# A change to a kernel

A Trainium2 kernel in Tile. Each change is traced through the code before it is run; then its result is given, and at the end why.

## The inputs

From the reference program:

~~~python
D_MODEL = 1024
BATCH = 1
SEQ = 512
DEPTH = 2
MLA_HEADS = 8
QK_NOPE_DIM = 64
QK_ROPE_DIM = 32
QK_HEAD_DIM = QK_NOPE_DIM + QK_ROPE_DIM
V_HEAD_DIM = 64
Q_LORA_RANK = 384
KV_LORA_RANK = 256
ROPE_THETA = 10000.0
Q_BLOCK = 128
RWKV_HEAD_DIM = 64
RWKV_HEADS = 4
RWKV_WIDTH = RWKV_HEADS * RWKV_HEAD_DIM
DECAY_LORA = 64
AAA_LORA = 64
GATE_LORA = 128
MV_LORA = 32
GN_EPS = 64e-5
CONV_WIDTH = 256
CONV_K = 3
D_FF = 4 * D_MODEL
N_BRANCH = 3
NORM_EPS = 1e-6
GATE_COLS = N_BRANCH * D_MODEL
MLA_COLS = Q_LORA_RANK + KV_LORA_RANK + QK_ROPE_DIM
RWKV_COLS = 3 * RWKV_WIDTH + DECAY_LORA + AAA_LORA + GATE_LORA
CONV_COLS = 3 * CONV_WIDTH
IN_COLS = GATE_COLS + MLA_COLS + RWKV_COLS + CONV_COLS
kernel_name = 'hybrid_mla_rwkv7_shortconv_block'
~~~

The reference program's inputs, by name, type and shape:

~~~text
x: float32 [1, 512, 1024]
positions: int32 [1, 512]
attn_norm: float32 [2, 1024]
w_in: float32 [2, 1024, 5536]
mla_q_a_norm: float32 [2, 384]
mla_wq_b: float32 [2, 384, 768]
mla_kv_a_norm: float32 [2, 256]
mla_wkv_b: float32 [2, 256, 1024]
mla_q_norm: float32 [2, 96]
mla_k_norm: float32 [2, 96]
mla_w_o: float32 [2, 512, 1024]
rwkv_mu: float32 [2, 1024]
rwkv_w0: float32 [2, 256]
rwkv_w2: float32 [2, 64, 256]
rwkv_a0: float32 [2, 256]
rwkv_a2: float32 [2, 64, 256]
rwkv_g2: float32 [2, 128, 256]
rwkv_k_k: float32 [2, 256]
rwkv_k_a: float32 [2, 256]
rwkv_r_k: float32 [2, 4, 64]
rwkv_ln_w: float32 [2, 256]
rwkv_ln_b: float32 [2, 256]
rwkv_w_o: float32 [2, 256, 1024]
rwkv_v1: float32 [1, 1024, 32]
rwkv_v_mu: float32 [1, 32]
rwkv_v0: float32 [1, 256]
rwkv_v2: float32 [1, 32, 256]
conv_w: float32 [2, 3, 256]
conv_w_o: float32 [2, 256, 1024]
w_out: float32 [2, 1024, 1024]
mlp_norm: float32 [2, 1024]
w_up: float32 [2, 1024, 4096]
w_down: float32 [2, 4096, 1024]
~~~

## The kernel

This version passes the check below. Parts that the changes do not touch are left out, as marked.

~~~python
import math
import numpy as np
import concourse.bass as bass
from concourse import mybir
F32 = mybir.dt.float32
F32R = mybir.dt.float32r
BF16 = mybir.dt.bfloat16
I32 = mybir.dt.int32
AF = mybir.ActivationFunctionType
ALU = mybir.AluOpType
AX = mybir.AxisListType
PSUM = bass.MemoryType.PSUM
P = 128
T = 512
D = 1024
NL = 2
NB = T // P
KD = D // P
DFF = 4096
RW = 256
C = 64
EPS = 1e-6
GN_EPS = 64e-5
HD = 96
SM_SCALE = HD ** -0.5
DECAY_C = math.exp(-0.5)
FC = {"ss": 9, "pk": 16, "am": (50, 40), "tri0": 6, "tri1": 10, "join0": 22, "join1": 9, "join2": 8, "in1": 9, "py": 2,
      "pS": 6, "pc": 9, "pr": 3, "pg": 6, "end": 8, "k0": 8, "kT": 6, "q0": 38, "q1": 38, "qT": 10,
      "att": [8, 6, 4, 3]}
WARM = 9
RW_ORDER = [6, 2, 0, 4, 3, 1, 5, 7]
WW = 512
def _cols(w):
    k, n = w.shape
    return w.reshape(k // P, P, n).transpose(1, 0, 2).reshape(P, -1)
def _blocks(inp, l):
# ... lines 37 to 44 left out
    first.append(w_in[:, r0 + RW_ORDER[3] * P:r0 + (RW_ORDER[3] + 1) * P])
    for k in range(KD):
        out.append(np.concatenate([f[k * P:(k + 1) * P] for f in first], axis=1))
    out.append(_cols(ex))
# ... lines 49 to 70 left out
    for q in range(4):
# ... lines 72 to 74 left out
        for m in range(8):
            out.append(_cols(inp["w_down"][l][q * 1024:(q + 1) * 1024, m * P:(m + 1) * P]))
    halves = []
    for b in out:
        halves += [b] if b.shape[1] <= WW else [b[:, i:i + WW] for i in range(0, b.shape[1], WW)]
    return halves
PC = {}
_n = 0
# ... lines 83 to 87 left out
NPC = _n
def _params(inp, l):
    a = np.zeros((P, NPC), np.float32)
    def put(name, v):
        v = v.reshape(-1, P).T
        a[:, PC[name]:PC[name] + v.shape[1]] = v
# ... lines 94 to 107 left out
def _small(inp, l):
    a = np.zeros((P, 3 * RW), np.float32)
    a[0:64, 0:RW] = inp["rwkv_w2"][l]
    a[64:128, 0:RW] = inp["rwkv_a2"][l]
    a[:, RW:2 * RW] = inp["rwkv_g2"][l]
    if l > 0:
        a[32:64, 2 * RW:3 * RW] = inp["rwkv_v2"][l - 1]
    return a
def pack(inp):
    inp = {k: np.asarray(v) for k, v in inp.items()}
    sizes, parts = [], []
    for l in range(NL):
        for b in _blocks(inp, l):
            sizes.append(b.shape[1])
            parts.append(np.ascontiguousarray(b).reshape(-1))
    return {
        "w": np.concatenate(parts),
        "wkv": np.ascontiguousarray(inp["mla_wkv_b"].reshape(NL, 2, P, 2, 512).transpose(0, 3, 1, 2, 4)),
        "wq": np.ascontiguousarray(inp["mla_wq_b"].reshape(NL, 3, P, 2, 384).transpose(0, 3, 1, 2, 4)),
# ... lines 127 to 133 left out
def trunk(tc, w, wkv, wq, xin, pos, pp, sm, rg, out, sizes):
    nc = tc.nc
    mm = nc.tensor.matmul
    from contextlib import ExitStack, nullcontext
    es = ExitStack()
    const = es.enter_context(tc.tile_pool(name="const", bufs=1))
    sbl = es.enter_context(tc.tile_pool(name="sbl", bufs=1))
    sb = es.enter_context(tc.tile_pool(name="sb", bufs=1))
    tiny = es.enter_context(tc.tile_pool(name="tiny", bufs=4))
    ps = es.enter_context(tc.tile_pool(name="ps", bufs=1, space=PSUM))
    dram = es.enter_context(tc.tile_pool(name="dram", bufs=1, space=bass.MemoryType.DRAM))
    BUFS = {"xg": 16, "mix": 8, "prep": 10, "am": 1, "ar": 4, "inv": 9, "tok": 2, "raw": 4, "hl": 4, "z": 2,
            "mg": 11, "col": 7, "kql": 4, "g": 2, "a": 2, "b": 2, "c": 2}
    cnt = [0]
    def tl(tag, shape=(P, T), dt=F32, bufs=None):
        cnt[0] += 1
        pool = sbl if tag in ("hi", "lo", "xg", "prep", "mix", "ar", "mg") else sb
        return pool.tile(list(shape), dt, tag=tag, name=f"{tag}_{cnt[0]}", bufs=bufs or BUFS[tag])
    def pt(tag, shape=(P, T)):
        cnt[0] += 1
        return ps.tile(list(shape), F32, tag="ps_" + tag, name=f"p{tag}_{cnt[0]}", bufs=BUFS[tag])
    def tn(n, dt=F32, tag="t16"):
        cnt[0] += 1
        return tiny.tile([P, n], dt, tag=tag, name=f"{tag}_{cnt[0]}", bufs=14)
    V, A, G = nc.vector, nc.scalar, nc.gpsimd
    ident = const.tile([P, P], F32, name="ident")
# ... lines 160 to 162 left out
    ones = const.tile([P, 2], F32, name="ones")
    V.memset(ones, 1.0)
    mhalf = const.tile([P, 1], F32, name="mhalf")
    V.memset(mhalf, -0.5)
    warm = const.tile([P, 2], F32, name="warm")
    A.activation(out=warm, in_=ones, func=AF.Exp)
    ppt = [const.tile([P, NPC], F32, name=f"pp{l}") for l in range(NL)]
# ... lines 170 to 172 left out
        mm(pwarm, ident, ident, start=True, stop=True)
# ... lines 174 to 176 left out
    def chain(mms):
        for i, (dst, a, b) in enumerate(mms):
            ins = mm(dst, a, b, start=(i == 0), stop=(i == len(mms) - 1))
            if i:
                tc.keep_in_program_order(ins)
    def weights():
        return ahead.pop(0) if ahead else load_weights()
    def load_weights(pieces=1):
# ... lines 185 to 190 left out
        for q in range(pieces):
            c = slice(q * n // pieces, (q + 1) * n // pieces)
            nc.sync.dma_start(out=raw[:, c], in_=w[off:off + n * P].rearrange("(p n) -> p n", p=P)[:, c])
            A.copy(hi[:, c], raw[:, c])
            V.tensor_tensor(out=lo[:, c], in0=raw[:, c], in1=hi[:, c], op=ALU.subtract)
        return hi, lo
    def weights_by(gains):
        i, off = wpos
        wpos[0], wpos[1] = i + 1, off + WW * P
        raw = tl("raw", (P, WW))
        nc.sync.dma_start(out=raw, in_=w[off:off + WW * P].rearrange("(p n) -> p n", p=P))
        wx = tl("inv").rearrange("p (k n) -> p k n", n=C)
        V.tensor_tensor(out=wx, in0=raw.rearrange("p (k n) -> p k n", n=C), in1=gains.unsqueeze(2).to_broadcast([P, KD, C]),
                        op=ALU.mult)
        return wx
    def load_kq(src):
        n = src.shape[1]
        raw = tl("raw", (P, WW))[:, 0:n]
        nc.sync.dma_start(out=raw, in_=src)
        hi = tl("prep", (P, T), F32R)[:, 0:n]
        lo = tl("kql", (P, 520), F32R)[:, 0:n]
        A.copy(hi, raw)
        V.tensor_tensor(out=lo, in0=raw, in1=hi, op=ALU.subtract)
        return hi, lo
    def gemm_steps(dst, wb, acts, off=0, step=P):
        n = len(acts)
        for k, (ah, al) in enumerate(acts):
            if wb is None:
                if k % 4 == 0:
                    hi, lo = weights()
                c0 = (k % 4) * P
            else:
                hi, lo = wb
                c0 = off + k * step
            mm(dst, hi[:, c0:c0 + P], ah, start=(k == 0), stop=False)
            yield
            mm(dst, hi[:, c0:c0 + P], al, start=False, stop=False)
            yield
            mm(dst, lo[:, c0:c0 + P], ah, start=False, stop=(k == n - 1))
            yield
    def run(steps, between=None):
        for i, _ in enumerate(steps):
            if between is not None and i % 2:
                next(between, None)
    def gemm(*args):
        run(gemm_steps(*args))
    last_split = []
    def split(tag, src, scale=None, tag_lo=None):
        hi = tl(tag, (P, T), F32R)
        lo = tl(tag_lo or tag, (P, T), F32R)
        if scale is None:
            A.copy(hi, src)
            V.tensor_tensor(out=lo, in0=src, in1=hi, op=ALU.subtract)
        else:
            last_split[:] = [
                A.activation(out=hi, in_=src, func=AF.Copy, scale=scale),
                V.scalar_tensor_tensor(out=lo, in0=src, scalar=scale, in1=hi, op0=ALU.mult, op1=ALU.subtract)]
        return hi, lo
    def places(m, tag):
        if tag is None:
            return tuple(tl("mix" if m < 4 else "prep", (P, T), F32R) for _ in range(2))
        if m < 4:
            both = tl("ar", (P, 2, T), F32R)
            return both[:, 0], both[:, 1]
        return tuple(tl(tag, (P, T), F32R) for _ in range(2))
    def split_into(hl, src):
        A.copy(hl[0], src)
        V.tensor_tensor(out=hl[1], in0=src, in1=hl[0], op=ALU.subtract)
    def rsqrt(v, n):
        y = tn(n)
        G.tensor_tensor(out=y, in0=v, in1=mhalf.to_broadcast([P, n]), op=ALU.pow)
        return y
    def token_ssq_steps(p4, acc):
        for b in range(NB):
            mm(p4[:, b:b + 1], acc[:, b * P:(b + 1) * P], ones[:, 0:1], start=(b == 0), stop=(b == NB - 1))
        yield
    def mean_rsqrt(p4, n, width):
        v = tn(width)
        V.tensor_scalar(out=v, in0=p4, scalar1=1.0 / n, scalar2=EPS, op0=ALU.mult, op1=ALU.add)
        return rsqrt(v, width)
    def spread(rs, dst, pst):
        pb = pt(pst)
        for b in range(NB):
            e = tl("tok", (P, 4, C)).rearrange("p a b -> p (a b)")[:, 0:P]
            V.tensor_copy(e, rs[:, b:b + 1].to_broadcast([P, P]))
            nc.tensor.transpose(pb[:, b * P:(b + 1) * P], e, ident)
        A.copy(dst, pb)
    def norm_in(xt, gcol):
        return [split("xg", xt[:, k], gcol[:, k:k + 1]) for k in range(KD)]
    def norm_scale(xt, squared, behind=None):
        acc = None
        for k in range(KD):
            s = tl("inv")
            with tc.issue_after(behind.ins) if behind else nullcontext():
                A.activation(out=s, in_=xt[:, k], func=AF.Square)
            if acc is None:
                acc = s
            else:
                n_ = tl("inv")
                V.tensor_tensor(out=n_, in0=acc, in1=s, op=ALU.add)
                acc = n_
        dst = tl("rstd", bufs=1)
        spread_at = []
        def steps():
            p4 = pt("c", (P, NB))
            for _ in token_ssq_steps(p4, acc):
                yield
            rs = mean_rsqrt(p4, D, NB)
            if squared:
                r2 = tn(NB)
                V.tensor_tensor(out=r2, in0=rs, in1=rs, op=ALU.mult)
                rs = r2
            spread_at.append(lambda: spread(rs, dst, "c"))
        return dst, steps(), lambda: spread_at[0]()
    xd = dram.tile([P, KD * T], F32, name="x_spill")
    zd = [dram.tile([P, KD * T], F32, name=f"z_spill{l}") for l in range(NL)]
    vd = dram.tile([P, 2 * T], F32, name="v_spill")
    xsrc = xin
    xt = tl("am", (P, KD, T))
    for k in range(KD):
        nc.sync.dma_start(out=xt[:, k], in_=xin[:, k * T:(k + 1) * T])
        if k < 4:
            ahead.append(load_weights(2 if k < 2 else 1))
    xg0 = norm_in(xt, ppt[0][:, PC["attn"]:PC["attn"] + 8])
    identb = const.tile([P, P], BF16, name="identb")
    V.tensor_copy(identb, ident)
    headsel = const.tile([P, 2], F32, name="headsel")
    V.memset(headsel, 0.0)
    V.memset(headsel[0:64, 0:1], 1.0)
    V.memset(headsel[64:128, 1:2], 1.0)
    bones = const.tile([P, P], F32, name="bones")
    V.memset(bones, 0.0)
    V.memset(bones[0:64, 0:64], 1.0)
    V.memset(bones[64:128, 64:128], 1.0)
    tmpa = sb.tile([P, T], F32, tag="inv", name="tmpa", bufs=BUFS["inv"])
    tmpb = sb.tile([P, T], F32, tag="inv", name="tmpb", bufs=BUFS["inv"])
    amask = const.tile([P, 2, 2, C], BF16, name="amask")
    for k_, op_ in enumerate((ALU.is_gt, ALU.is_ge)):
        m_ = tmpa[:, k_ * P:(k_ + 1) * P]
        V.tensor_copy(m_, bones)
        G.affine_select(out=m_, in_=m_, compare_op=op_, fill=0.0, base=0, pattern=[[1, P]], channel_multiplier=-1)
        for p_ in range(2):
            V.tensor_tensor(out=amask[:, p_, (p_ + k_ + 1) % 2], in0=m_[:, 0:C], in1=m_[:, C:P], op=ALU.add)
    x0 = const.tile([P, 16, 32], BF16, name="x0")
    id32 = tmpa[:, 0:32]
    V.tensor_reduce(out=id32, in_=ident.rearrange("p (q c) -> p c q", q=4), axis=AX.X, op=ALU.add)
    V.tensor_copy(tmpb.rearrange("p (j u) -> p j u", u=16), id32.unsqueeze(2).to_broadcast([P, 32, 16]))
    V.transpose(tmpa, tmpb)
    V.tensor_copy(x0.rearrange("p a b -> p (a b)"), tmpa)
    smask = const.tile([P, T], BF16, name="smask")
    V.memset(smask, 1.0)
    V.memset(smask.rearrange("p (c t) -> p c t", t=C)[:, :, 0:1], 0.0)
    cmask = const.tile([P, P], BF16, name="cmask")
    V.memset(cmask, 0.0)
    G.affine_select(out=cmask, in_=cmask, compare_op=ALU.is_ge, fill=-1e30, base=0,
                    pattern=[[-1, P]], channel_multiplier=1)
    pos_i = const.tile([P, NB], I32, name="pos_i")
    nc.sync.dma_start(out=pos_i, in_=pos)
    pos_f = const.tile([P, NB], F32, name="pos_f")
    V.tensor_copy(pos_f, pos_i)
    freq = const.tile([P, 16], F32, name="freq")
    fr = np.float32(10000.0) ** (-(np.arange(16, dtype=np.float32) * np.float32(2.0) / np.float32(32)))
    for i in range(16):
        G.memset(freq[:, i:i + 1], float(fr[i]))
    NR = NB * 16
    ang = tl("z")[:, 0:NB * 16].rearrange("p (a b) -> p a b", b=16)
    V.tensor_tensor(out=ang, in0=pos_f.unsqueeze(2).to_broadcast([P, NB, 16]),
                    in1=freq.unsqueeze(1).to_broadcast([P, NB, 16]), op=ALU.mult)
    af = ang.rearrange("p a b -> p (a b)")
    def rounded(dst, src):
        ti = tl("prep", (P, T), I32)[:, 0:NR]
        V.tensor_copy(ti, src)
        V.tensor_copy(dst, ti)
    two_pi = 2.0 * math.pi
    parts, rest = [], two_pi
    for _ in range(4):
        e = math.floor(math.log2(rest)) - 11
        c_ = math.floor(rest / 2.0 ** e) * 2.0 ** e
        parts.append(c_)
        rest -= c_
    nh, nl, ta, r_ = (tl("prep")[:, 0:NR] for i in range(4))
    V.tensor_scalar(out=ta, in0=af, scalar1=1.0 / (two_pi * 4096), scalar2=None, op0=ALU.mult)
    rounded(nh, ta)
    V.tensor_scalar(out=nh, in0=nh, scalar1=4096.0, scalar2=None, op0=ALU.mult)
    V.scalar_tensor_tensor(out=ta, in0=nh, scalar=-parts[0], in1=af, op0=ALU.mult, op1=ALU.add)
    V.scalar_tensor_tensor(out=ta, in0=nh, scalar=-parts[1], in1=ta, op0=ALU.mult, op1=ALU.add)
    V.tensor_scalar(out=ta, in0=ta, scalar1=1.0 / two_pi, scalar2=None, op0=ALU.mult)
    rounded(nl, ta)
    cur = af
    for c_ in parts:
        for n_ in (nh, nl):
            V.scalar_tensor_tensor(out=r_, in0=n_, scalar=-c_, in1=cur, op0=ALU.mult, op1=ALU.add)
            cur = r_
    V.tensor_scalar(out=ta, in0=r_, scalar1=math.pi, scalar2=-two_pi, op0=ALU.is_gt, op1=ALU.mult)
    V.tensor_tensor(out=r_, in0=r_, in1=ta, op=ALU.add)
    V.tensor_scalar(out=ta, in0=r_, scalar1=-math.pi, scalar2=two_pi, op0=ALU.is_lt, op1=ALU.mult)
    V.tensor_tensor(out=r_, in0=r_, in1=ta, op=ALU.add)
    V.tensor_scalar(out=r_, in0=r_, scalar1=3.1415925, scalar2=-3.1415925, op0=ALU.min, op1=ALU.max)
    cos = const.tile([P, NB, 16], F32, name="cos")
    sin = const.tile([P, NB, 16], F32, name="sin")
    halfpi = const.tile([P, 1], F32, name="halfpi")
    V.memset(halfpi, math.pi / 2)
    V.tensor_scalar(out=ta, in0=r_, scalar1=-1.0, scalar2=None, op0=ALU.mult)
    V.tensor_tensor(out=ta, in0=ta, in1=r_, op=ALU.max)
    A.activation(out=sin.rearrange("p a b -> p (a b)"), in_=r_, func=AF.Sin)
    A.activation(out=cos.rearrange("p a b -> p (a b)"), in_=ta, func=AF.Sin, scale=-1.0, bias=halfpi)
    rgt = []
    drv = []
    for l in range(NL):
        a = ppt[l]
        if l:
            nc.sync.dma_start(out=a, in_=pp[l])
        c_ = const.tile([P, 64], F32, name=f"rg{l}")
        nc.sync.dma_start(out=c_, in_=rg[l, 0].partition_broadcast(P))
        rgt.append(c_)
        d_ = const.tile([P, 13], F32, name=f"drv{l}")
        for k_, n_ in enumerate(("w0", "a0", "v0", "k_a")):
            V.tensor_scalar(out=d_[:, 2 * k_:2 * k_ + 2], in0=a[:, PC[n_]:PC[n_] + 2], scalar1=0.5,
                            scalar2=None, op0=ALU.mult)
        V.tensor_scalar(out=d_[:, 8:10], in0=d_[:, 6:8], scalar1=-1.0, scalar2=1.0,
                        op0=ALU.mult, op1=ALU.add)
        V.tensor_scalar(out=d_[:, 11:13], in0=a[:, PC["k_k"]:PC["k_k"] + 2], scalar1=-1.0, scalar2=None, op0=ALU.mult)
        V.memset(d_[:, 10:11], 1.0)
        V.scalar_tensor_tensor(out=d_[0:64, 10:11], in0=a[0:64, PC["qn"]:PC["qn"] + 1], scalar=SM_SCALE,
                               in1=a[0:64, PC["kn"]:PC["kn"] + 1], op0=ALU.mult, op1=ALU.mult)
        V.tensor_scalar(out=c_[:, 0:32], in0=c_[:, 0:32], scalar1=SM_SCALE, scalar2=None, op0=ALU.mult)
        drv.append(d_)
    es.enter_context(tc.manual_schedule(engines={mybir.EngineType.PE}))
    for l in range(NL):
        pr, dv, rgl = ppt[l], drv[l], rgt[l]
        def pcol(name, k=0, n=1):
            return pr[:, PC[name] + k:PC[name] + k + n]
        xg = norm_in(xt, pr[:, PC["attn"]:PC["attn"] + 8]) if l else xg0
        rstd, normed_steps, normed_spread = norm_scale(xt, False, None if l else last_split[0])
        mixed = {}
        def shifted(c, mu, dst):
            p0, p1 = dst.start_partition(), dst.start_partition() + dst.shape[0]
            G.tensor_tensor(out=dst, in0=c[p0:p1, 0:T], in1=c[p0:p1, 1:T + 1], op=ALU.subtract)
            V.scalar_tensor_tensor(out=dst, in0=dst, scalar=mu, in1=c[p0:p1, 1:T + 1],
                                   op0=ALU.mult, op1=ALU.add)
        def rwkv_gemm(pst="g", between=None):
            pg = pt(pst)
            run(gemm_steps(pg, None, xg), between)
            return pg
        def rwkv_cols(t, pg):
            c = tl("col", (P, T + 1))
            V.memset(c[:, 0:1], 0.0)
            with tc.high_priority():
                V.tensor_tensor(out=c[:, 1:T + 1], in0=pg, in1=rstd, op=ALU.mult)
            m_ = tl("mix")
            shifted(c, pcol("mu", t), m_)
            mixed[t] = m_
        pgs = [pt(pst) for pst in ("g", "g", "a", "b")]
        for k, (ah, al) in enumerate(xg):
            hi, lo = weights()
            for t, pg in enumerate(pgs):
                c = slice(t * P, (t + 1) * P)
                mm(pg, hi[:, c], ah, start=(k == 0), stop=False)
                mm(pg, hi[:, c], al, start=False, stop=False)
                mm(pg, lo[:, c], ah, start=False, stop=(k == KD - 1))
        for _ in normed_steps:
            pass
        sl = tl("sm", (P, 3 * RW), bufs=1)
        nc.sync.dma_start(out=sl, in_=sm[l])
        halves = (slice(0, C), slice(C, P))
        wx = weights_by(pr[:, PC["attn"]:PC["attn"] + 8])
        pe = pt("a")
        for k in range(KD):
            i = k % 2
            mm(pe[halves[i]], wx[:, k], xt[:, k], start=(k < 2), stop=(k >= KD - 2))
        pgs.append(pt("b"))
        for i, _ in enumerate(gemm_steps(pgs[4], None, xg)):
            if i == 8:
                normed_spread()
        for t in RW_ORDER[:3]:
            rwkv_cols(t, pgs.pop(0))
        odd = tl("inv")
        A.copy(odd[0:64], pe[64:128])
        ext = tl("ext", (P, T + 1), bufs=1)
        V.memset(ext[0:64, 0:1], 0.0)
        V.tensor_tensor(out=ext[0:64, 1:T + 1], in0=pe[0:64], in1=odd[0:64], op=ALU.add)
        V.tensor_tensor(out=ext[0:64, 1:T + 1], in0=ext[0:64, 1:T + 1], in1=rstd[0:64], op=ALU.mult)
        rwkv_cols(RW_ORDER[3], pgs[0])
        rwkv_cols(RW_ORDER[4], pgs[1])
        for t in RW_ORDER[5:]:
            rwkv_cols(t, rwkv_gemm())
        craw, mg, oc = [], [], []
        ob = []
        def evacuated(pg, c):
            with tc.high_priority():
                V.tensor_tensor(out=c, in0=pg, in1=rstd, op=ALU.mult)
            return c
        def gate_steps(z):
            pz = pt("g")
            yield from gemm_steps(pz, None, xg)
            with tc.high_priority():
                V.tensor_tensor(out=z, in0=pz, in1=rstd, op=ALU.mult)
                A.activation(out=z, in_=z, func=AF.Tanh, scale=0.5)
        def branch_steps(z, wb, acts, off, step, dst):
            po = pt("g")
            yield from gemm_steps(po, wb, acts, off, step)
            with tc.high_priority():
                V.scalar_tensor_tensor(out=dst, in0=z, scalar=1.0, in1=po, op0=ALU.add, op1=ALU.mult)
        def independent():
            for t in range(5):
                pg = pt("g")
                yield from gemm_steps(pg, None, xg)
                craw.append(evacuated(pg, tl("col", (P, T + 1))[:, 0:T]))
            for j in range(2):
                cols = []
                for _ in range(3):
                    pg = pt("g")
                    yield from gemm_steps(pg, None, xg)
                    cols.append(evacuated(pg, tl("mg")))
                    if len(cols) == 2:
                        u = tl("kql", (P, 520))[:, 0:T + 2]
                        G.memset(u[:, 0:2], 0.0)
                        G.tensor_tensor(out=u[:, 2:T + 2], in0=cols[0], in1=cols[1], op=ALU.mult)
                y_ = tl("mg")
                V.tensor_scalar(out=y_, in0=u[:, 0:T], scalar1=pcol("conv", j), scalar2=None, op0=ALU.mult)
                V.scalar_tensor_tensor(out=y_, in0=u[:, 1:T + 1], scalar=pcol("conv", 2 + j), in1=y_, op0=ALU.mult, op1=ALU.add)
                V.scalar_tensor_tensor(out=y_, in0=u[:, 2:T + 2], scalar=pcol("conv", 4 + j), in1=y_, op0=ALU.mult, op1=ALU.add)
                G.tensor_tensor(out=y_, in0=y_, in1=cols[2], op=ALU.mult)
                hi = tl("mg", (P, T), F32R)
                lo = tl("mg", (P, T), F32R)
                A.copy(hi, y_)
                G.tensor_tensor(out=lo, in0=y_, in1=hi, op=ALU.subtract)
                oc.append((hi, lo))
            for m in range(8):
                z = tl("z")
                yield from gate_steps(z)
                nc.sync.dma_start(out=zd[l][:, m * T:(m + 1) * T], in_=z)
            for m in range(8):
                if m % 2 == 0:
                    wb = weights()
                z = tl("z")
                yield from gate_steps(z)
                mg.append(tl("mg"))
                yield from branch_steps(z, wb, oc, (m % 2) * P, 256, mg[m])
            for m in range(8):
                if m % 2 == 0:
                    wb = weights()
                z = tl("z")
                yield from gate_steps(z)
                yield from branch_steps(z, wb, ob, (m % 2) * P, 256, z)
                G.tensor_tensor(out=mg[m], in0=mg[m], in1=z, op=ALU.add)
        others = independent()
        def fill(n):
            for _ in range(n):
                next(others, None)
        TW = tl("prep")
        xwa = mixed[6]
        A.activation(out=TW[0:64], in_=xwa[0:64], func=AF.Tanh)
        rt = [mixed[0], mixed[1]]
        kt = [mixed[2], mixed[3]]
        vt = [mixed[4], mixed[5]]
        if l > 0:
            xv = tl("prep")
            shifted(ext, pr[32:64, PC["v_mu"]:PC["v_mu"] + 1], xv[32:64])
        AR, BK, bon = [], [], []
        eC = const.tile([P, 2, 8], F32, name=f"eC{l}")
        def bct(t_):
            return t_.rearrange("p (b c t) -> p b c t", b=NB, t=C)
        pss = pt("c", (P, NB, 2, 2))
        sqs = []
        for j in range(2):
            sq = tl("inv")
            A.activation(out=sq, in_=kt[j], func=AF.Square, scale=pcol("k_k", j))
            sqs.append(sq)
        fill(FC["ss"])
        for j, sq in enumerate(sqs):
            for b in range(NB):
                mm(pss[:, b, j, :], sq[:, b * P:(b + 1) * P], headsel, start=True, stop=True)
        vss = tn(16)
        V.tensor_scalar(out=vss, in0=pss.rearrange("p a b c -> p (a b c)"), scalar1=1e-24, scalar2=None, op0=ALU.max)
        rs16v = rsqrt(vss, 16).rearrange("p (b j h) -> p b j h", b=NB, j=2)
        lws, as_ = [], []
        for j in range(2):
            pw, pa = pt("a"), pt("b")
            mm(pw, sl[0:64, j * P:(j + 1) * P], TW[0:64], start=True, stop=True)
            mm(pa, sl[64:128, j * P:(j + 1) * P], xwa[64:128], start=True, stop=True)
            lw = tl("prep")
            A.activation(out=lw, in_=pw, func=AF.Tanh, scale=0.5, bias=dv[:, j:j + 1])
            a_ = tl("prep")
            A.activation(out=a_, in_=pa, func=AF.Tanh, scale=0.5, bias=dv[:, 2 + j:3 + j])
            lws.append(lw)
            as_.append(a_)
        vg = []
        if l > 0:
            for j in range(2):
                pv = pt("a")
                mm(pv, sl[32:64, 2 * RW + j * P:2 * RW + (j + 1) * P], xv[32:64], start=True, stop=True)
                s_ = tl("prep")
                A.activation(out=s_, in_=pv, func=AF.Tanh, scale=0.5, bias=dv[:, 4 + j:5 + j])
                vg.append(s_)
        AM = tl("am", (P, 4, NB, 2, P))
        for j in range(2):
            lw, a_ = lws[j], as_[j]
            V.tensor_scalar(out=lw, in0=lw, scalar1=-DECAY_C / 2, scalar2=-DECAY_C / 2, op0=ALU.mult, op1=ALU.add)
            W_ = tl("prep")
            V.tensor_tensor_scan(out=W_, data0=smask, data1=lw, initial=0.0, op0=ALU.mult, op1=ALU.add)
            k2 = tl("prep")
            A.activation(out=k2, in_=a_, func=AF.Identity, scale=dv[:, 6 + j:7 + j], bias=dv[:, 8 + j:9 + j])
            V.tensor_tensor(out=k2, in0=k2, in1=kt[j], op=ALU.mult)
            A.activation(out=a_, in_=a_, func=AF.Copy, scale=-0.5, bias=-0.5)
            eW = tl("kql", (P, 520)).rearrange("p (c t) -> p c t", t=C + 1)
            V.memset(eW[:, :, 0:1], 1.0)
            A.activation(out=eW[:, :, 1:C + 1], in_=W_.rearrange("p (c t) -> p c t", t=C), func=AF.Exp)
            eN = W_
            A.activation(out=eN, in_=W_, func=AF.Exp, scale=-1.0)
            A.copy(eC[:, j, :], eW[:, :, C])
            ex = tl("prep").rearrange("p (b h c) -> p b h c", b=NB, h=2)
            A.copy(ex, rs16v[:, :, j, :].unsqueeze(3).to_broadcast([P, NB, 2, C]))
            fill(FC["pk"])
            pk = pt("c")
            for b in range(NB):
                nc.tensor.transpose(pk[:, b * P:(b + 1) * P], ex[:, b].rearrange("p h c -> p (h c)"), ident)
            kk = tl("prep")
            V.scalar_tensor_tensor(out=kk, in0=kt[j], scalar=dv[:, 11 + j:12 + j], in1=pk, op0=ALU.mult, op1=ALU.mult)
            ar = tl("ar", (P, NB, 4, C))
            bk = tl("ar", (P, NB, 4, C))
            with tc.high_priority():
                V.tensor_tensor(out=ar[:, :, 1:3], in0=bct(kk), in1=eW[:, :, 0:C].rearrange("p (b c) t -> p b c t", b=NB),
                                op=ALU.mult)
                V.tensor_tensor(out=ar[:, :, 0:4:3], in0=bct(rt[j]),
                                in1=eW[:, :, 1:C + 1].rearrange("p (b c) t -> p b c t", b=NB), op=ALU.mult)
                V.tensor_tensor(out=kk, in0=kk, in1=a_, op=ALU.mult)
                V.tensor_tensor(out=bk[:, :, 1:3], in0=bct(kk), in1=bct(eN), op=ALU.mult)
                V.tensor_tensor(out=bk[:, :, 0:4:3], in0=bct(k2), in1=bct(eN), op=ALU.mult)
            AR.append(ar)
            BK.append(bk)
            fill(FC["am"][j])
            for bb in range(2):
                pqs = [pt("ab"[hp], (P, 2, 2, P)) for hp in range(2)]
                for b2 in range(2):
                    for p in range(2):
                        b = 2 * bb + b2
                        for hp in range(2):
                            hs = slice(hp * C, hp * C + C)
                            mm(pqs[hp][:, b2, p], bk[hs, b, 2 * p:2 * p + 2].rearrange("k s t -> k (s t)"),
                               ar[hs, b, 2 * p:2 * p + 2].rearrange("k s t -> k (s t)"), start=True, stop=True)
                for hp in range(2):
                    V.tensor_tensor(out=AM[:, 2 * j + hp, 2 * bb:2 * bb + 2], in0=pqs[hp],
                                    in1=amask.rearrange("p a b c -> p a (b c)").unsqueeze(1).to_broadcast([P, 2, 2, P]),
                                    op=ALU.mult)
            if l > 0:
                s_ = vg[j]
                vf = tl("prep")
                nc.sync.dma_start(out=vf, in_=vd[:, j * T:(j + 1) * T])
                V.tensor_scalar(out=s_, in0=s_, scalar1=0.5, scalar2=0.5, op0=ALU.mult, op1=ALU.add)
                V.tensor_tensor(out=vf, in0=vf, in1=vt[j], op=ALU.subtract)
                V.tensor_tensor(out=vf, in0=vf, in1=s_, op=ALU.mult)
                V.tensor_tensor(out=vt[j], in0=vt[j], in1=vf, op=ALU.add)
            else:
                nc.sync.dma_start(out=vd[:, j * T:(j + 1) * T], in_=vt[j])
            V.scalar_tensor_tensor(out=k2, in0=rt[j], scalar=pcol("r_k", j), in1=k2, op0=ALU.mult, op1=ALU.mult)
            pb = pt("c")
            mm(pb, bones, k2, start=True, stop=True)
            bo = tl("mix")
            V.tensor_tensor(out=bo, in0=pb, in1=vt[j], op=ALU.mult)
            bon.append(bo)
        AMu = AM.rearrange("p h b c t -> p (h b) c t")
        At = []
        for s_ in range(2):
            dg = tl("inv")
            d4 = dg.rearrange("p (t d u) -> p d u t", t=16, d=2)
            for q in range(4):
                qs, c2 = slice(32 * q, 32 * q + 32), q // 2
                c0 = c2 * C + (q % 2) * 32 + s_ * 16
                (V.tensor_copy if q % 2 else A.copy)(
                    d4[qs], AMu[qs, :, 1 - c2, c0:c0 + 16].unsqueeze(1).to_broadcast([32, 2, 16, 16]))
            at = tl("inv")
            V.transpose(at, dg)
            V.memset(at[:, s_ * 16:s_ * 16 + 15 * 33 + 1:33], 1.0)
            At.append(at.rearrange("p (t i) -> p t i", i=32))
        Xs = tl("inv", (P, 16, 32))
        V.tensor_copy(Xs, x0)
        while len(craw) < 5:
            fill(1)
        sums = []
        for t0, t1 in ((0, 2), (2, 5)):
            acc = None
            for t in range(t0, t1):
                s = tl("inv")
                A.activation(out=s, in_=craw[t], func=AF.Square)
                if acc is not None:
# ... lines 677 to 679 left out
        for t in range(1, 32):
# ... lines 681 to 686 left out
            if t == 16:
                for i, acc in enumerate(sums):
                    sums[i] = pt("c", (P, NB))
                    for _ in token_ssq_steps(sums[i], acc):
                        pass
        xj = tl("inv")
        V.transpose(xj, Xs.rearrange("p a b -> p (a b)"))
        Xh = tl("inv", (P, 16, 32))
        A.copy(Xh, xj.rearrange("p (j u) -> p u j", u=16))
        Zf = [tl("prep").rearrange("p (u t) -> p u t", t=C) for _ in range(2)]
        for j in range(2):
# ... lines 698 to 712 left out
        for c2, up_ in enumerate(ups):
            (V.tensor_copy if c2 else A.copy)(T1[up_], pT1[c2][up_])
        fill(FC["join1"])
        pZ = [pt("ab"[c2], (P, 16, 32)) for c2 in range(2)]
# ... lines 717 to 720 left out
        for j in range(2):
            for c2, lo_ in enumerate(los):
                (V.tensor_copy if c2 else A.copy)(Zf[j][lo_, :, 32:64], pZ[c2][lo_, 8 * j:8 * j + 8])
        fill(FC["join2"])
        hss = [slice(h * C, (h + 1) * C) for h in range(4)]
        jss = [slice(j * P, (j + 1) * P) for j in range(2)]
        halves = (slice(0, C), slice(C, P))
        yt = [tl("mix") for _ in range(2)]
        def chunk_inputs(b):
            bkts = []
            for p in range(2):
# ... lines 732 to 734 left out
                bkt = tl("bkt", (P, RW), bufs=3)
                A.copy(bkt, pq)
                bkts.append(bkt)
            pv = pt("c", (P, RW))
# ... lines 739 to 741 left out
            for p in range(2):
                A.copy(uvs[p][halves[p]], pv[halves[p]])
            yield
            prs = [pt("b", (P, RW)) for _ in range(2)]
            for h, hs in enumerate(hss):
                for p in range(2):
                    mm(prs[p][halves[1 - p], hs], AM[halves[p], h, b, p, halves[1 - p]], uvs[p][halves[p], hs],
                       start=True, stop=True)
            for p in range(2):
                rv = tl("rv", (P, RW), bufs=2)
                A.copy(rv[halves[1 - p]], prs[p][halves[1 - p]])
                ready.append((bkts[p], uvs[p], rv))
            yield
        def chunk_outputs(c, uv, R_, yb):
            p, b = c % 2, c // 2
            yr = halves[p]
            py = pt("c", (P, RW))
            for h, hs in enumerate(hss):
                mm(py[yr, hs], AM[:, h, b, p, yr], uv[:, hs], start=True, stop=True)
            yf = yb.rearrange("p h c -> p (h c)")
            if c:
                V.tensor_tensor(out=yf[yr], in0=py[yr], in1=R_[yr], op=ALU.add)
            else:
                A.copy(yf[yr], py[yr])
        def group_norm(yb):
            mn = tn(4)
            V.tensor_reduce(out=mn, in_=yb, axis=AX.X, op=ALU.add)
            V.tensor_scalar(out=mn, in0=mn, scalar1=-1.0 / C, scalar2=None, op0=ALU.mult)
            V.tensor_tensor(out=yb, in0=yb, in1=mn.unsqueeze(2).to_broadcast([P, 4, C]), op=ALU.add)
            sq = tl("tok", (P, 4, C))
            A.activation(out=sq, in_=yb, func=AF.Square)
            vr = tn(4)
            V.tensor_reduce(out=vr, in_=sq, axis=AX.X, op=ALU.add)
            V.tensor_scalar(out=vr, in0=vr, scalar1=1.0 / C, scalar2=GN_EPS, op0=ALU.mult, op1=ALU.add)
            rs = rsqrt(vr, 4)
            V.tensor_tensor(out=yb, in0=yb, in1=rs.unsqueeze(2).to_broadcast([P, 4, C]), op=ALU.mult)
        def feature_major(b, yb):
            pq = pt("c", (P, 2, P))
            for j in range(2):
                nc.tensor.transpose(pq[:, j], yb[:, 2 * j:2 * j + 2].rearrange("p h c -> p (h c)"), ident)
            for j in range(2):
                V.tensor_scalar(out=yt[j][:, b * P:(b + 1) * P], in0=pq[:, j],
                                scalar1=pcol("ln_w", j), scalar2=pcol("ln_b", j), op0=ALU.mult, op1=ALU.add)
        codes = []
        def code_split(t):
            gcol = pcol("kva", t) if t < 2 else pcol("qa", t - 2)
            hi = tl("prep", (P, T), F32R)
            A.activation(out=hi, in_=craw[t], func=AF.Copy, scale=gcol)
            lo = tl("col", (P, T + 1), F32R)[:, 0:T]
            V.scalar_tensor_tensor(out=lo, in0=craw[t], scalar=gcol, in1=hi, op0=ALU.mult, op1=ALU.subtract)
            codes.append((hi, lo))
# ... lines 793 to 798 left out
        for c in range(8):
            b, p = c // 2, c % 2
            rr, yr = halves[1 - p], halves[p]
            bkt, uv, rv = ready.pop(0)
            if c:
# ... lines 804 to 806 left out
                R_ = tl("rr", (P, RW), bufs=2)
                V.tensor_tensor(out=R_[rr], in0=pc[rr], in1=rv[rr], op=ALU.add)
                A.copy(R_[yr], pc[yr])
                fill(FC["py"])
                chunk_outputs(*last)
# ... lines 812 to 814 left out
            else:
                R_ = rv
# ... lines 817 to 844 left out
            S = Sn
# ... lines 846 to 852 left out
        def rope(dst, src, c3, s3, n):
            t1 = tl("ta", (P, 4, 16), bufs=2)
            t2 = tl("ta", (P, 4, 16), bufs=2)
            x1, x2 = src[:, :, 0:16], src[:, :, 16:32]
            V.tensor_tensor(out=t1[:, 0:n], in0=x1, in1=c3, op=ALU.mult)
            G.tensor_tensor(out=t2[:, 0:n], in0=x2, in1=s3, op=ALU.mult)
            V.tensor_tensor(out=dst[:, :, 0:16], in0=t1[:, 0:n], in1=t2[:, 0:n], op=ALU.subtract)
            t1 = tl("ta", (P, 4, 16), bufs=2)
            t2 = tl("ta", (P, 4, 16), bufs=2)
            V.tensor_tensor(out=t1[:, 0:n], in0=x1, in1=s3, op=ALU.mult)
            G.tensor_tensor(out=t2[:, 0:n], in0=x2, in1=c3, op=ALU.mult)
            V.tensor_tensor(out=dst[:, :, 16:32], in0=t1[:, 0:n], in1=t2[:, 0:n], op=ALU.add)
        def shared_key():
            pq = pt("c", (P, NB, 32))
            for b in range(NB):
                nc.tensor.transpose(pq[:, b], ext[0:32, 1 + b * P:1 + (b + 1) * P], ident[0:32, 0:32])
            kpe = tl("tok", (P, 4, C))[:, :, 0:32]
            V.tensor_copy(kpe, pq)
# ... lines 871 to 880 left out
        def heads_ssq(src, w, ss):
            for h in range(4):
                jk = tl("tok", (P, 4, C))
                A.activation(out=jk.rearrange("p h c -> p (h c)")[:, 0:w], in_=src[:, h, 0:w], func=AF.Square,
                             accum_out=ss[:, h:h + 1])
        def k_products(hf):
# ... lines 887 to 889 left out
            for b in range(NB):
# ... lines 891 to 899 left out
                A.activation(out=Vm[hf][b // 2][:, b % 2], in_=pk4[:, :, C:2 * C], func=AF.Copy, scale=rs_kv[:, b:b + 1])
                kf = tl("inv")[:, 0:4 * HD].rearrange("p (h c) -> p h c", c=HD)
                V.tensor_scalar(out=kf[:, :, 0:C], in0=pk4[:, :, 0:C], scalar1=rs_kv[:, b:b + 1], scalar2=None, op0=ALU.mult)
                heads_ssq(kf, C, ss[:, 4 * b:4 * b + 4])
# ... lines 904 to 907 left out
        def k_finish(hf, kfs, rk):
            kT.append([tl("ar", (P, 2, T)) for _ in range(2)] if hf == 0 else [kq1[:, 0:2], kq1[:, 2:4]])
            for b in range(NB):
# ... lines 911 to 919 left out
                for i in range(2):
                    A.copy(kT[hf][i][0:HD, :, blk], pq[0:HD, 2 * i:2 * i + 2])
        def q_products(hf):
            wqs = [load_kq(wq[l, hf, kc]) for kc in range(3)]
            ss, qfs = tn(16), []
            for b in range(NB):
                blk = slice(b * P, (b + 1) * P)
                pk = pt("ab"[b % 2], (P, 384))
                for kc in range(3):
# ... lines 929 to 932 left out
                    mm(pk, cl[:, blk], whi, start=False, stop=(kc == 2))
                qf = tl("inv")[:, 0:4 * HD].rearrange("p (h c) -> p h c", c=HD)
                V.tensor_scalar(out=qf.rearrange("p h c -> p (h c)"), in0=pk, scalar1=rs_q[:, b:b + 1], scalar2=None, op0=ALU.mult)
                heads_ssq(qf, HD, ss[:, 4 * b:4 * b + 4])
# ... lines 937 to 963 left out
        A.activation(out=sg, in_=mixed[7], func=AF.Tanh, scale=0.5)
        V.tensor_scalar(out=sg, in0=sg, scalar1=0.5, scalar2=0.5, op0=ALU.mult, op1=ALU.add)
# ... lines 966 to 970 left out
        for j in range(2):
# ... lines 972 to 975 left out
            hi = tl("mix", (P, T), F32R)
            A.copy(hi, yt[j])
            lo = tl("col", (P, T + 1), F32R)[:, 0:T] if j else tl("mix", (P, T), F32R)
            V.tensor_tensor(out=lo, in0=yt[j], in1=hi, op=ALU.subtract)
# ... lines 980 to 988 left out
        def scores(hf, b, h):
# ... lines 990 to 996 left out
            V.tensor_reduce(out=nm[:, h:h + 1], in_=psc[:, 0:n], axis=AX.X, op=ALU.max, negate=True)
            pe = tl("inv")
            A.activation(out=pe[:, 0:n], in_=psc[:, 0:n], func=AF.Exp, bias=nm[:, h:h + 1], accum_out=rsum[:, h:h + 1])
            rec = tn(1)
            V.reciprocal(rec, rsum[:, h:h + 1])
            V.tensor_scalar(out=pe[:, 0:n], in0=pe[:, 0:n], scalar1=rec, scalar2=None, op0=ALU.mult)
            return pe
        def transposed(pe, b, h):
            n = (b + 1) * P
            pq = pt("b")
            for kb in range(b + 1):
                nc.tensor.transpose(pq[:, kb * P:(kb + 1) * P], pe[:, kb * P:(kb + 1) * P], ident)
            pT = tl("inv")
            (V.tensor_copy if h % 2 else A.copy)(pT[:, 0:n], pq[:, 0:n])
            return pT
        def values(hf, b, pT):
            blk = slice(b * P, (b + 1) * P)
            po = pt("c", (P, 2, P))
            for f in range(2):
                for kb in range(b + 1):
                    for i in range(2):
                        mm(po[halves[i], f], Vm[hf][kb // 2][:, kb % 2, 2 * f + i], pT[2 * f + i][:, kb * P:(kb + 1) * P],
                           start=(kb == 0), stop=(kb == b))
            for f in range(2):
                hi, lo = oa[2 * hf + f]
                A.copy(hi[:, blk], po[:, f])
                V.tensor_tensor(out=lo[:, blk], in0=po[:, f], in1=hi[:, blk], op=ALU.subtract)
        units = [(hf, b, h) for hf in range(2) for b in range(NB) for h in range(4)]
# ... lines 1025 to 1038 left out
        for m in range(8):
            wb = weights()
            z = tl("inv")
            nc.sync.dma_start(out=z, in_=zd[l][:, m * T:(m + 1) * T])
            run(branch_steps(z, wb, oa, 0, P, z))
            merged.append(places(m, "mix"))
            with tc.high_priority() if m > 5 else nullcontext():
                (V if m > 5 else G).tensor_tensor(out=mg[m], in0=mg[m], in1=z, op=ALU.add)
                split_into(merged[m], mg[m])
        xt = tl("am", (P, KD, T))
        for i in range(2):
            nc.sync.dma_start(out=xt[:, 4 * i:4 * i + 4].rearrange("p a t -> p (a t)"),
                              in_=xsrc[:, i * 4 * T:(i + 1) * 4 * T])
        for m in range(8):
            pg = pt("g")
            gemm(pg, None, merged)
            xm = xt[:, m]
            V.scalar_tensor_tensor(out=xm, in0=pg, scalar=0.5, in1=xm, op0=ALU.mult, op1=ALU.add)
        h2 = norm_in(xt, pr[:, PC["mlp"]:PC["mlp"] + 8])
        rstd2, h2_steps, h2_spread = norm_scale(xt, True)
        ptags = ["g", "a", "b", "c"]
        pi = 0
        for q in range(4):
            us = []
            for m in range(8):
# ... lines 1064 to 1066 left out
                if (q, m) == (0, 2):
                    h2_spread()
                rl = tl("inv")
                A.activation(out=rl, in_=pu, func=AF.Relu)
                V.tensor_tensor(out=rl, in0=pu, in1=rl, op=ALU.mult)
                us.append(places(m, "mg") if q % 2 else places(m, None))
                split_into(us[m], rl)
            for m in range(8):
                pd = pt(ptags[pi % 4])
                pi += 1
                gemm(pd, None, us)
                d_ = tl("inv")
                V.tensor_tensor(out=d_, in0=pd, in1=rstd2, op=ALU.mult)
                xm = xt[:, m]
                V.tensor_tensor(out=xm, in0=xm, in1=d_, op=ALU.add)
                if q == 3:
# ... lines 1083 to 1086 left out
def kernel(**inputs):
# ... lines 1088 to 1093 left out
    for name, a in packed.items():
        arrays[f"in_{name}_dram"] = a
        args.append(nc.dram_tensor(f"in_{name}_dram", a.shape, mybir.dt.from_np(a.dtype), kind="ExternalInput").ap())
    args.append(nc.dram_tensor("out_0_dram", (P, KD * T), F32, kind="ExternalOutput").ap())
# ... lines 1098 to 1100 left out
    got = np.asarray(r.results[0]["out_0_dram"])
    return np.ascontiguousarray(got.reshape(P, KD, T).transpose(2, 1, 0).reshape(1, T, D))
~~~

## The check

Each version is built for the chip and then run in the instruction-level simulator with its race detector on. The run must end, and the outputs must be finite and agree with the reference within bounds. A version can fail by a data race, a semaphore race, a deadlock, NaN or inf, wrong values, a read of memory that it has not written, or a refusal by the build. The simulator fills memory that was never written with NaN and refuses most reads of bytes that still belong to an earlier tile. Tile gives a tile its slot at its first write; tiles of one tag take their slots in the order in which the code first writes them, while other ready work may be reordered; a deadlock over slots is found when the kernel is built.

## Change 1, to the kernel above

~~~diff
--- before.py
+++ after.py
@@ -455,21 +455,24 @@
         halves = (slice(0, C), slice(C, P))
         wx = weights_by(pr[:, PC["attn"]:PC["attn"] + 8])
         pe = pt("a")
+        parts = 2 if l else 4
+        w_ = P // parts
         for k in range(KD):
-            i = k % 2
-            mm(pe[halves[i]], wx[:, k], xt[:, k], start=(k < 2), stop=(k >= KD - 2))
+            i = k % parts
+            mm(pe[i * w_:(i + 1) * w_], wx[:, k, 0:w_], xt[:, k], start=(k < parts), stop=(k >= KD - parts))
         pgs.append(pt("b"))
         for i, _ in enumerate(gemm_steps(pgs[4], None, xg)):
             if i == 8:
                 normed_spread()
         for t in RW_ORDER[:3]:
             rwkv_cols(t, pgs.pop(0))
-        odd = tl("inv")
-        A.copy(odd[0:64], pe[64:128])
         ext = tl("ext", (P, T + 1), bufs=1)
         V.memset(ext[0:64, 0:1], 0.0)
-        V.tensor_tensor(out=ext[0:64, 1:T + 1], in0=pe[0:64], in1=odd[0:64], op=ALU.add)
-        V.tensor_tensor(out=ext[0:64, 1:T + 1], in0=ext[0:64, 1:T + 1], in1=rstd[0:64], op=ALU.mult)
+        for i in range(1, parts):
+            odd = tl("inv")
+            A.copy(odd[0:w_], pe[i * w_:(i + 1) * w_])
+            V.tensor_tensor(out=ext[0:w_, 1:T + 1], in0=ext[0:w_, 1:T + 1] if i > 1 else pe[0:w_], in1=odd[0:w_], op=ALU.add)
+        V.tensor_tensor(out=ext[0:w_, 1:T + 1], in0=ext[0:w_, 1:T + 1], in1=rstd[0:w_], op=ALU.mult)
         rwkv_cols(RW_ORDER[3], pgs[0])
         rwkv_cols(RW_ORDER[4], pgs[1])
         for t in RW_ORDER[5:]:
~~~

### Trace

1. The hunk, line by line.
 - `parts = 2 if l else 4` and `w_ = P // parts` are two new Python assignments. Layer 0 gets 4 parts of 32, layer 1 gets 2 parts of 64.
 - The matmul now writes `pe[i * w_:(i + 1) * w_]` (tag `ps_a`, one bank) from `wx[:, k, 0:w_]`, with start on `k < parts` and stop on `k >= KD - parts`.
 - The single `odd` tile is removed. `ext` and its memset now precede the copies.
 - A loop over `range(1, parts)` takes one `inv` tile per trip, copies a slice of `pe` into it and adds it into `ext[0:w_, 1:T + 1]`.
 - The scaling by `rstd` now covers `0:w_`.

2. Layer 1 by hand: `parts` = 2, `w_` = 64. The destinations are `pe[0:64]` and `pe[64:128]`, the weights are `wx[:, k, 0:64]` (all C columns), start holds for k = 0, 1 and stop for k = 6, 7. The add loop has one trip, i = 1: `odd[0:64]` from `pe[64:128]`, then `ext[0:64]` = `pe[0:64] + odd[0:64]`. These are the removed lines with the memset moved ahead of the copy. The memset writes column 0 only and the add writes columns 1 to 512, so the two do not overlap.

3. Layer 0 matmuls: `w_` = 32.
 - k = 0 goes to `pe[0:32]`, start.
 - k = 1 goes to 32:64, k = 2 to 64:96 and k = 3 to 96:128, each with start.
 - k = 4 returns to 0:32 with start False and stop True, and k = 7 ends 96:128.
 Each quadrant thus gets exactly two products: (0,4), (1,5), (2,6), (3,7). All eight contraction tiles appear once.

4. Does one group's start clear another's bits? All four groups share a bank and are open together. The Trainium skill's PSUM page gives the cleared region as the whole bank times the 32-partition quadrants the matmul writes. M = 32 from 0, 32, 64 or 96 is exactly one quadrant. The start at k = 3 touches only 96:128, so the bits set at k = 0 survive until k = 4 accumulates. PE order is held by `tc.manual_schedule(engines={mybir.EngineType.PE})`. The groups do not disturb each other.

5. Is the operand form legal? The stationary operand is [128, 32], unit step, fp32. The moving operand is `xt[:, k]`, [128, 512] fp32, and the output is 512 fp32 columns in one bank. The skill's TensorE page lists output start partitions 0/32/64/96 as column tiles and asks that a 32-wide output sit at `32j:32j+32`, which all four do. The same page calls quadrant 3 of the `xbus_sel` table unsupported, but it also reports a 4×4 packing of 16 tiles, so column tile 96 is usable. Both operands start at partition 0 with K = 128, so there is one row tile, and the hazard of different row tiles in one bank does not arise. A builder limit specific to fp32 at column 96 is not shown by any printed line.

6. Layer 0 adds.
 - i = 1: `odd[0:32]` from `pe[32:64]`, then `ext[0:32, 1:]` = `pe[0:32] + odd`.
 - i = 2: `odd` from `pe[64:96]`, then `ext += odd`.
 - i = 3: `odd` from `pe[96:128]`, then `ext += odd`.
 `in0` is `pe` only for i = 1, so `ext` is never read before its first write over those columns. The result is the sum of four quadrants, that is the full K = 1024 product. The in-place add has identical input and output ranges, so each element is read where it is written.

7. Engine rules. ScalarE reads PSUM at partitions 32, 64 and 96 and writes SBUF at 0, fp32 throughout. The printed code already moves 64:128 to 0:64 this way, and these starts are quadrant boundaries. VectorE has one PSUM input for i = 1. For i = 2, 3 it has two SBUF inputs, both starting at partition 0, so the different-quadrant hang condition is absent. The `rstd[0:w_]` multiply also starts both inputs in quadrant 0.

8. Can the two engines collide on the bank? The ScalarE copy for i = 2 has no data link to the VectorE add for i = 1, which reads `pe[0:32]`. The accesses are to quadrants 2 and 0, and the PSUM page measures different quadrants of one bank as clean. Tile also orders same-bank accesses of two engines within a tensor. The reads after matmuls get their waits from the tracked accesses to `pe`.

9. Who reads `ext[32:64, 1:]` in layer 0, now unwritten? The readers shown are `shifted(ext, ..., xv[32:64])`, under `if l > 0`, and the transpose in `shared_key` of `ext[0:32, ...]`. `shifted` takes its rows from `dst`, here 32:64, and only runs in layer 1, where all 64 rows are written. `vg` and the `sl[32:64, ...]` matmul are also under `if l > 0`. Part of `shared_key` is left out; the printed part needs rows 0:32 only.

10. Are columns 0:32 of the weights the right ones? Output row r comes from column r of `wx[:, k]`, and before the change rows 0:32 of `ext` came from columns 0:32. `wx` is [P, 8, 64] in both layers and `weights_by` still advances `wpos` by `WW * P`, so the weight stream stays aligned whatever `_blocks` packs into the second half.

11. Slots. `inv` has 9. In layer 0 `wx` holds one until k = 7, the squares and sums of `norm_scale` end with `token_ssq_steps`, and three `odd` tiles come in turn, each freed by its own add. None of those adds waits on a later matmul. `ps_a` has 2: one for `pgs[2]` and one for `pe`, freed by the third copy before `pw` needs a slot. `ext` has one buffer, and layer 1's memset waits for layer 0's transposes, which PE issued long before. No cycle forms. No tile grows.

12. Do these names shadow something live? `parts` earlier holds the 2π pieces, consumed by `for c_ in parts` before the layer loop; no printed closure reads it. `w_` differs from `w` and `W_`. `i` is rebound by the following loops before use. This closes on the printed lines.

13. Rounding: four fp32 partial sums instead of two change only the association of the sum, far below a bound that the F32R splits already meet. The riskiest new access is the matmul into `pe[96:128]` beside three open groups; it closes on the per-quadrant clear and the four legal column tiles. The remaining doubt is an unseen builder limit on that tile or an unseen reader of `ext[32:64]` in layer 0. The forecast is that the version passes.

Verdict before the run: it passes the check (chance of passing: 86 in 100).

### Result

The version passed the check. It also gave the right result on a Trainium2 chip.

## Why change 1 passed

A near version read memory that it had not written, or went out of bounds:

~~~text
RuntimeError: Attempt to read data for sbuf tensor ext_95_538 (id: 116) accessed memory that's partially uninitialized
~~~

From that version to this one:

~~~diff
--- before.py
+++ after.py
@@ -473,5 +473,5 @@
             A.copy(odd[0:w_], pe[i * w_:(i + 1) * w_])
             V.tensor_tensor(out=ext[0:w_, 1:T + 1], in0=ext[0:w_, 1:T + 1] if i > 1 else pe[0:w_], in1=odd[0:w_], op=ALU.add)
-        V.tensor_tensor(out=ext[0:64, 1:T + 1], in0=ext[0:64, 1:T + 1], in1=rstd[0:64], op=ALU.mult)
+        V.tensor_tensor(out=ext[0:w_, 1:T + 1], in0=ext[0:w_, 1:T + 1], in1=rstd[0:w_], op=ALU.mult)
         rwkv_cols(RW_ORDER[3], pgs[0])
         rwkv_cols(RW_ORDER[4], pgs[1])
~~~

In layer 0 `parts` is 4 and `w_` is 32, so the adds write only `ext[0:32, 1:T + 1]`. The memset covers rows 0:64 but only column 0. Rows 32:64 of columns 1 to 512 therefore stay unwritten in that layer, and every later access must avoid them.

The scaling does so through `ext[0:w_, 1:T + 1]` and `rstd[0:w_]`. The near version kept `ext[0:64, 1:T + 1]` there, and the simulator stopped on `ext_95_538` as "partially uninitialized". The message gives neither instruction nor layer. The reader is the multiply in layer 0, since it is the only line that differs from the version that passed and layer 1 writes all 64 rows.

The printed later readers also fit. The transposes in `shared_key` take `ext[0:32, ...]`, and `shifted(ext, ..., xv[32:64])` stands under `if l > 0`, where `w_` is 64.

The second risk is four accumulation groups open in one bank. By the Trainium skill's page on PSUM, a first matmul clears the bank's `has_written` bits, not its data, and only in the 32-partition quadrants it writes. Each group owns one quadrant: k = 0 and 4, 1 and 5, 2 and 6, 3 and 7. The start at k = 3 thus spares the partial sum of k = 0.

The trace in hindsight. The forecast was right. Step 9 decided it: it asked who reads rows 32:64 of `ext` in layer 0 and found only guarded or narrower readers; step 6 covered the in-place adds. The scaling line, where the near version broke, got only its operands' quadrants in step 7 and its rows in step 1. Step 9 rested partly on left-out lines of `shared_key`, and step 5 left open a builder limit at column tile 96. The pass settles both for this kernel: no unwritten row was read and the build accepted the tile. The right result on the chip also supports the per-quadrant clearing of step 4 here.

To carry over. When a change narrows the rows written to a tile in one layer only, check that every later access in that layer, in-place scaling included, narrows with it. When it splits one accumulation into several groups that are open together in a bank, each with its own start, check that each owns whole 32-partition quadrants.
